# A change to a kernel

A Trainium2 kernel in raw Bass. Each change is traced through the code before it is run; then its result is given, and at the end why.

## The inputs

From the reference program:

~~~python
D_MODEL = 1024
BATCH = 1
SEQ = 256
DEPTH = 2
N_MIXERS = 2
D_FF = 2816
NORM_EPS = 1e-6
N_NORMS = 6
MACARON_WEIGHT = 0.5
GLA_HEADS = 4
GLA_DK = D_MODEL // 2
GLA_DV = D_MODEL
GLA_HK = GLA_DK // GLA_HEADS
GLA_HV = GLA_DV // GLA_HEADS
GLA_RANK = 16
GLA_GATE_NORMALIZER = 16.0
GLA_CHUNK = 64
GLA_IN = 2 * GLA_DK + 2 * GLA_DV + GLA_RANK
SSD_EXPAND = 2
SSD_DI = SSD_EXPAND * D_MODEL
SSD_HEADDIM = 64
SSD_HEADS = SSD_DI // SSD_HEADDIM
SSD_STATE = 128
SSD_GROUPS = 8
SSD_HPG = SSD_HEADS // SSD_GROUPS
SSD_CONV = 4
SSD_CHUNK = 64
SSD_CONV_DIM = SSD_DI + 2 * SSD_GROUPS * SSD_STATE
SSD_IN = SSD_DI + SSD_CONV_DIM + SSD_HEADS
kernel_name = 'hybrid_gla_ssd_macaron_sandwich'
_drawn_inputs = setup_inputs
def setup_inputs(seed: int = 0) -> dict:
    key = jax.random.key(seed)
    ks = jax.random.split(key, 20)
    f32 = jnp.float32
    n_gla = (DEPTH + 1) // 2
    n_ssd = DEPTH // 2
    def nrm(k, shape, scale):
        return jax.random.normal(k, shape, f32) * scale
    x = nrm(ks[0], (BATCH, SEQ, D_MODEL), 1.0)
    ffn_w_gate = nrm(ks[1], (DEPTH, 2, D_MODEL, D_FF), D_MODEL ** -0.5)
    ffn_w_up = nrm(ks[2], (DEPTH, 2, D_MODEL, D_FF), D_MODEL ** -0.5)
    ffn_w_down = nrm(ks[3], (DEPTH, 2, D_FF, D_MODEL), D_FF ** -0.5)
    norm_gain = 1.0 + nrm(ks[4], (DEPTH, N_NORMS, D_MODEL), 0.05)
    gla_w_in = nrm(ks[5], (n_gla, D_MODEL, GLA_IN), D_MODEL ** -0.5)
    gla_w_gk2 = nrm(ks[6], (n_gla, GLA_RANK, GLA_DK), GLA_RANK ** -0.5)
    gla_b_gk = nrm(ks[7], (n_gla, GLA_DK), 0.1)
    gla_norm = 1.0 + nrm(ks[8], (n_gla, GLA_DV), 0.05)
    gla_w_out = nrm(ks[9], (n_gla, GLA_DV, D_MODEL), GLA_DV ** -0.5)
    ssd_w_in = nrm(ks[10], (n_ssd, D_MODEL, SSD_IN), D_MODEL ** -0.5)
    ssd_conv_w = nrm(ks[11], (n_ssd, SSD_CONV, SSD_CONV_DIM), SSD_CONV ** -0.5)
    ssd_conv_b = nrm(ks[12], (n_ssd, SSD_CONV_DIM), 0.05)
    dt0 = jnp.exp(jax.random.uniform(ks[13], (n_ssd, SSD_HEADS), f32, math.log(1e-3), math.log(0.1)))
    ssd_dt_bias = dt0 + jnp.log(-jnp.expm1(-dt0))
    ssd_A_log = jnp.log(jax.random.uniform(ks[14], (n_ssd, SSD_HEADS), f32, 1.0, 16.0))
    ssd_D = 1.0 + nrm(ks[15], (n_ssd, SSD_HEADS), 0.1)
    ssd_norm = 1.0 + nrm(ks[16], (n_ssd, SSD_DI), 0.05)
    ssd_w_out = nrm(ks[17], (n_ssd, SSD_DI, D_MODEL), SSD_DI ** -0.5)
    return {'x': x, 'ffn_w_gate': ffn_w_gate, 'ffn_w_up': ffn_w_up, 'ffn_w_down': ffn_w_down,
            'norm_gain': norm_gain, 'gla_w_in': gla_w_in, 'gla_w_gk2': gla_w_gk2, 'gla_b_gk': gla_b_gk,
            'gla_norm': gla_norm, 'gla_w_out': gla_w_out, 'ssd_w_in': ssd_w_in, 'ssd_conv_w': ssd_conv_w,
            'ssd_conv_b': ssd_conv_b, 'ssd_dt_bias': ssd_dt_bias, 'ssd_A_log': ssd_A_log, 'ssd_D': ssd_D,
            'ssd_norm': ssd_norm, 'ssd_w_out': ssd_w_out}
def setup_inputs(seed=0):
    import zlib
    import numpy as np
    out = dict(_drawn_inputs(seed))
    spreads = {}
    factors = {}
    for name, (base, spread) in spreads.items():
        noise = np.random.default_rng([zlib.crc32(name.encode()), seed]).standard_normal(out[name].shape)
        drawn = base * np.exp(spread * noise) if base else spread * noise
        out[name] = __import__('jax').numpy.asarray(drawn.astype(out[name].dtype))
    for name, factor in factors.items():
        out[name] = (out[name] * factor).astype(out[name].dtype)
    return out
~~~

## The kernel

This version passes the check below. Parts that the changes do not touch are left out, as marked.

~~~python
from contextlib import ExitStack
import concourse.bass as bass
from concourse import mybir
ALU = mybir.AluOpType
ACT = mybir.ActivationFunctionType
F32 = mybir.dt.float32
F32R = mybir.dt.float32r
I32 = mybir.dt.int32
P = 128
T = 256
NT = T // P
D = 1024
# ... lines 13 to 16 left out
NF = D_FF // UW
EPS = 1e-6
CH = 64
HPG = 4
HD = 64
GLA_H = 4
GLA_RANK = 16
SSD_G = 8
SSD_H = 32
DI = 2048
CONV = 4
MAGIC = float(0x5F3759DF)
NEVER = -1.0e30
SLOT_P1, SLOT_P2, SLOT_P3, SLOT_O = 0, 1, 2, 3
# ... lines 31 to 37 stand in the diff
GROUP_COLS = HPG * T
PHASES = [("ffn", 0, 0), ("gla", 0, 0), ("ffn", 0, 1), ("ffn", 1, 0), ("ssd", 0, 0), ("ffn", 1, 1)]
NPH = len(PHASES)
# ... lines 41 to 46 left out
def out_unit(g, n, n0):
    if isinstance(g, int) and g == n - 1:
        return SLOT_P3, n + n0[SLOT_P3]
    return SLOT_O, g + n0[SLOT_O]
def used_before(phase, slot):
    return sum(uses_in(PHASES[q][0], slot) for q in range(phase))
# ... lines 53 to 62 left out
def gate_units_before(phase):
    return hidden_before(phase) + sum(PHASES[q][0] in PAIRED for q in range(phase))
# ... lines 65 to 70 left out
def pipeline(eng, n, body):
    body(0, True, False, False)
    body(1, True, True, False)
# ... lines 74 to 81 stand in the diff
    def __call__(self, ins):
        self.start(ins)
        self.wait()
    def start(self, ins):
        self.k += 1
        ins.then_inc(self.sem, 1)
    def wait(self):
        self.eng.wait_ge(self.sem, self.base + self.k)
    def body(self, i, start, per):
        self.before = self.base + self.k
        self.base, self.k = i * per + (self.before - start * per), 0
# ... lines 93 to 95 left out
def trunk(nc, x, ffn_w_gate, ffn_w_up, ffn_w_down, norm_gain, gla_w_in, gla_w_gk2, gla_b_gk,
          gla_norm, gla_w_out, ssd_w_in, ssd_conv_w, ssd_conv_b, ssd_dt_bias, ssd_A_log, ssd_D,
          ssd_norm, ssd_w_out, out):
    with ExitStack() as ctx:
        def sb(name, shape, dt=F32):
            return ctx.enter_context(nc.sbuf_tensor(name, shape, dt))
        def sem(name):
            return ctx.enter_context(nc.semaphore(name))
# ... lines 104 to 107 left out
        hT = sb("hT", [P, 2, 2, 2, T], F32R)
        exps = sb("exps", [P, SSD_G * GROUP_COLS])
# ... lines 110 to 114 left out
        fm = sb("fm", [P, 4, T])
        xdt = sb("xdt", [P, NT, 256])
        xw = sb("xw", [P, NT, 256])
        dx = sb("dx", [P, NT, 256])
        wm = sb("wm", [P, NT, HPG, P])
        zf = sb("zf", [P, NT, 256])
        zs = sb("zs", [P, NT, 256])
        vs = sb("vs", [P, NT, 256])
        yn = sb("yn", [P, NT, 256])
        dtw = sb("dtw", [P, KD, SSD_H])
        sw = sb("sw", [P, KD, 2, SSD_H], F32R)
        ident = sb("ident", [P, P])
        tri = sb("tri", [P, P])
        ones = sb("ones", [P, P])
        zr = sb("zr", [P, P], F32R)
        pcol = sb("pcol", [P, 2, P])
        xtok = scr[:, 0, 0:512].rearrange("p (t n) -> p t n", t=NT)
        st = scr[:, 0, 512:1280].rearrange("p (c n) -> p c n", c=3)
        bcb = scr[:, 0, 1280:1664]
# ... lines 134 to 139 left out
        cs_rows = nc.dram_tensor("cs_rows", (SSD_H, T), F32, kind="Internal").ap()
        hb = sb("hb", [P, 3, SSD_H])
        dtv = sb("dtv", [P, 8, NT, SSD_H])
        edl = sb("edl", [P, 4, SSD_H])
        sm = sb("sm", [P, 48])
        ps = ctx.enter_context(nc.psum_tensor("ps", [P, 8, 512], F32))
# ... lines 146 to 152 stand in the diff
            [sm[:, o + t:o + t + 1] for t in range(NT)] for o in (4, 6, 10, 12, 32, 34, 36, 38, 40, 42, 44))
        R, R2 = sm[:, 42:44], sm[:, 46:48]
        GAINED = scr[:, 1, D:2 * D], scr[:, 0, D:2 * D]
        DT, DA, CS, CSL, WST, CDEC, TA, TB = range(8)
        NEG = DA
        A, B, C, E = 4, 5, 6, 7
# ... lines 159 to 162 left out
        tile_mm = [sem(f"tile_mm{s}") for s in range(4)]
# ... lines 164 to 187 left out
        cs_copied, cs_stored, cs_causal, decay_done = (sem(n) for n in ("cs_copied", "cs_stored", "cs_causal", "decay_done"))
        cs_loaded = [sem(f"cs_loaded{g}") for g in range(SSD_G)]
        p1_out, p2_out, p3_out = sem("p1_out"), sem("p2_out"), sem("p3_out")
        conv_step, feat_done = sem("conv_step"), sem("feat_done")
        tok_T, tok_out, tok_mul = sem("tok_T"), sem("tok_out"), sem("tok_mul")
        e_mm, e_out, w_done = sem("e_mm"), sem("e_out"), sem("w_done")
        upd_mm, state_done = sem("upd_mm"), sem("state_done")
        in_mm, off_mm = sem("in_mm"), sem("off_mm")
# ... lines 196 to 201 stand in the diff
        @block.sync
        def _(sp):
# ... lines 204 to 376 left out
                def heads(ap, n):
                    return ap.rearrange("p t (h o) -> p t h o", o=1).broadcast_to([P, n, HPG, HD])
                def by_head(buf):
                    return buf[:, :, :].rearrange("p t (h d) -> p t h d", h=HPG)
# ... lines 381 to 413 left out
        def _(act):
            def hi(slot, count):
                act.wait_ge(loaded[slot], (count + 1) * 32)
                if not (isinstance(count, int) and count == 0):
                    act.wait_ge(tile_mm[slot], count * 2)
                act.activation(ws[:, slot, 0, :], raw[:, slot, :], ACT.Copy).then_inc(hi_done[slot], 1)
# ... lines 420 to 533 left out
                def body(u, down, par, early):
                    unit = u + units
                    hi(*down)
                    for q in range(3 if early else 2):
                        gate_up_hi(unit + 1, q)
                    for t in range(NT):
                        gate(unit, t, A)
                    hT_high(u + hiddens, 0, par)
                    hT_high(u + hiddens, 1, par)
                    for q in range(3 if early else 2, NQ):
                        gate_up_hi(unit + 1, q)
# ... lines 545 to 617 left out
            def ssd_start(n0):
# ... lines 619 to 636 left out
                for c in range(4):
                    act.wait_ge(conv_step, 12 if c > 1 else 6)
                    tile = c if c < 2 else 8 * c
                    act.activation(fm[:, c, :], ca[:, c, :], ACT.Silu, bias=pcol[:, 1, tile:tile + 1]).then_inc(feat_done, 1)
                tiles_out(SLOT_P3, n0[SLOT_P3], C, [zf[:, t, :] for t in range(2)], p3_out)
            def mixer(ph, kind, n):
                G = groups_before(kind)
# ... lines 644 to 653 stand in the diff
                                act.wait_ge(y_done, g - 1)
                            else:
                                act.wait_ge(y_out, 2 * (g - 1 + G))
                        act.wait_ge(p3_out if ssd else p2_out, 2 * (g - 1 + G) + 2)
                        act.activation(zs[:, :, :], zf[:, :, :], ACT.Silu).then_inc(zs_done, 1)
# ... lines 659 to 664 left out
                    def transposed(bank):
                        act.wait_ge(yT_mm, g - 2 + G + 1)
                        par = 0 if scan else 1
                        for j in range(2):
                            act.activation(hT[:, par, j, 0, :], ps[:, bank, j * T:(j + 1) * T], ACT.Copy,
                                           scale=pcol[:, 1, bass.ds(2 * g + (gain0 - 4 + j), 1)]).then_inc(yT_hi, 1)
# ... lines 671 to 681 left out
                    if proj:
                        hi(SLOT_P3, g + n0[SLOT_P3])
                        if ssd:
                            features_out(SLOT_P2, g + n0[SLOT_P2], g, 2, p2_out)
                        else:
                            tiles_out(SLOT_P2, g + n0[SLOT_P2], A, [zf[:, c, :] for c in range(2)], p2_out, RPRE)
# ... lines 688 to 699 stand in the diff
                        decays(g)
                    def feature(c):
                        act.wait_ge(conv_step, 12 * g + (12 if c > 1 else 6))
                        tile = 2 * g + c if c < 2 else g + 8 * c
                        act.activation(fm[:, c, :], ca[:, c, :], ACT.Silu,
                                       bias=pcol[:, 1, bass.ds(tile, 1)]).then_inc(feat_done, 1)
# ... lines 706 to 712 left out
                    if scan:
                        act.wait_ge(off_mm, g - 1 + G + 1)
                    if proj and ssd:
                        feature(3)
                    if scan:
                        if ssd:
                            act.wait_ge(y_done, g)
# ... lines 720 to 729 stand in the diff
            boundary(0)
            for ph, (kind, layer, which) in enumerate(PHASES):
                if kind == "ffn":
# ... lines 733 to 741 left out
        def _(dve):
            step = Links(dve, dve_step)
            def lo(slot, count):
                dve.wait_ge(hi_done[slot], count + 1)
                low_part(slot, slice(0, UNIT)).then_inc(lo_done[slot], 1)
# ... lines 747 to 762 left out
            def newton(y, mh, a, last):
                step(dve.scalar_tensor_tensor(out=a, in0=y, scalar=mh, in1=y, op0=ALU.mult, op1=ALU.mult))
                last(dve.scalar_tensor_tensor(out=y, in0=a, scalar=1.5, in1=y, op0=ALU.add, op1=ALU.mult))
# ... lines 766 to 808 left out
            def gate_up_lo(unit, q):
                dve.wait_ge(gu_hi, unit * 4 + (q + 1))
                c = slice(q * QW, (q + 1) * QW)
                dve.tensor_tensor(ws[:, 0:2, 1, c], raw[:, 0:2, c], ws[:, 0:2, 0, c].bitcast(F32),
                                  ALU.subtract).then_inc(gu_lo, 1)
# ... lines 814 to 822 left out
            def boundary(b):
# ... lines 824 to 841 left out
                if mixed:
# ... lines 843 to 852 left out
                    dve.tensor_tensor(sw[:, :, 1, 0:SSD_H], dtw[:, :, :], sw[:, :, 0, 0:SSD_H].bitcast(F32),
                                      ALU.subtract).then_inc(small_lo, 1)
                    x_low(b, 1, range(KD))
                    lo(SLOT_P2, used_before(b, SLOT_P2))
# ... lines 857 to 862 stand in the diff
                    x_low(b, 0, range(KD // 2, KD // 2 + 2))
                x_update(b, 1, 0)
                if b < NPH:
# ... lines 866 to 871 left out
            def ffn(ph):
# ... lines 873 to 972 left out
            def convolution(g, c0):
                for k in range(CONV - 1):
                    for j in range(2):
                        c = c0 + j
                        tile = 2 * g + c if c < 2 else g + 8 * c
                        src, tap = feat[:, c, k:k + T], pcol[:, 0, bass.ds(tile + 32 * k, 1)]
                        if k > 0:
                            dve.wait_ge(conv_step, 12 * g + (3 * c0 + 2 * k + j - 1))
                        dve.scalar_tensor_tensor(out=ca[:, c, :], in0=src, scalar=tap, in1=ca[:, c, :],
                                                 op0=ALU.mult, op1=ALU.add).then_inc(conv_step, 1)
# ... lines 983 to 1018 left out
            def mixer(ph, kind, n):
                G = groups_before(kind)
                n0 = first_use(ph)
                ssd = kind == "ssd"
                gain0 = GS0 if ssd else GG0
                def by_head(ap):
# ... lines 1025 to 1034 stand in the diff
                        for j in range(2):
                            dve.wait_ge(yT_hi, 2 * (g - 2 + G) + 2)
                            dve.scalar_tensor_tensor(out=hT[:, par, j, 1, :], in0=ps[:, bank, j * T:(j + 1) * T],
                                                     scalar=pcol[:, 1, bass.ds(2 * g + (gain0 - 4 + j), 1)],
                                                     in1=hT[:, par, j, 0, :].bitcast(F32), op0=ALU.mult,
                                                     op1=ALU.subtract).then_inc(yT_lo, 1)
                    if outp and (proj or not scan):
                        transposed(C)
                    if proj:
                        if ssd:
                            dve.wait_ge(p1_out, c0 + 2)
                            dve.wait_ge(feat_done, 4 * (g + G))
# ... lines 1047 to 1086 stand in the diff
                            dve.wait_ge(yT_mm, g - 1 + G)
                        if ssd:
                            dve.wait_ge(tok_mul, 4 * g)
                            dve.wait_ge(in_mm, g)
                            y_all = yn[:, :, :].rearrange("p t n -> p (t n)")
                            hs = bass.ds((g - 1) * HPG, HPG)
# ... lines 1093 to 1098 left out
                            dve.wait_ge(zs_done, g - 1 + G + 1)
                            dve.tensor_tensor(y_all, y_all, zs[:, :, :].rearrange("p t n -> p (t n)"), ALU.mult).then_inc(y_done, 1)
                        else:
                            dve.wait_ge(zs_done, g - 1 + G + 1)
                            for t in range(NT):
                                dve.wait_ge(y_sq, 2 * (g - 1 + G) + t + 1)
# ... lines 1105 to 1116 stand in the diff
                        ss = sm[:, 8:10]
                        if not ssd:
                            step(dve.tensor_tensor(sm[:, 24:26], ss, R2, ALU.mult))
# ... lines 1120 to 1123 left out
                        if ssd:
                            dve.wait_ge(y_done, g)
                        else:
# ... lines 1127 to 1133 stand in the diff
                per = SSD_STEPS if ssd else GLA_STEPS
                with dve.Fori(2, n - 1) as g:
                    step.body(g, 2, per)
# ... lines 1137 to 1144 stand in the diff
            for ph, (kind, layer, which) in enumerate(PHASES):
                if kind == "ffn":
                    ffn(ph)
# ... lines 1148 to 1156 left out
        def _(pe):
# ... lines 1158 to 1207 left out
            def token_tiles(slot, banks, tiles=(0, 1)):
                for t in tiles:
                    for k in range(KD):
                        for a, b in ((0, 0), (0, 1), (1, 0)):
                            mm = pe.matmul(ps[:, banks + t, 0:UW], xT[:, k, a, t * P:(t + 1) * P],
                                           ws[:, slot, b, k * UW:(k + 1) * UW],
                                           start=(k == 0 and a + b == 0), stop=(k == KD - 1 and a == 1),
                                           skip_group_check=True)
                    mm.then_inc(tile_mm[slot], 1)
# ... lines 1217 to 1221 left out
            def split(slot, count):
                pe.wait_ge(lo_done[slot], count + 1)
# ... lines 1224 to 1335 left out
            def ssd_start(ph, n0):
# ... lines 1337 to 1361 left out
                token_tiles(SLOT_P3, C)
            def mixer(ph, kind, n):
# ... lines 1364 to 1374 stand in the diff
                        if scan and not first:
                            pe.wait_ge(y_out, c0 - 2)
                        if scan:
                            pe.wait_ge(p2_out, c0)
                        feature_tiles(SLOT_P1, A)
                    def transpose_rows(bank):
                        pe.wait_ge(yn_done, 2 * (g - 2 + G) + 2)
                        for j in range(2):
                            for t in range(NT):
# ... lines 1384 to 1399 stand in the diff
                        transpose_rows(C)
# ... lines 1401 to 1414 stand in the diff
                        if ssd:
                            feature_tiles(SLOT_P2, A)
# ... lines 1417 to 1419 left out
                            open_banks()
                    if scan:
# ... lines 1422 to 1451 stand in the diff
                            pe.wait_ge(e_out, g)
                        if not ssd:
# ... lines 1454 to 1495 stand in the diff
                    pe.matmul(ps[:, 0, :].rearrange("p (o n) -> p o n", o=4), zr[:, :], zeros, start=True, stop=True,
                              skip_group_check=True)
            pe.wait_ge(consts, CONST_IDENT + 1)
            warm(5)
            pe.wait_ge(grow_in, 16)
            pe.transpose(ps[:, 3, 0:12 * KD], grow, ident[0:12 * KD, 0:12 * KD]).then_inc(gains_T, 1)
# ... lines 1502 to 1532 left out
~~~

## The check

Each version is built for the chip and then run in the instruction-level simulator with its race detector on. The run must end, and the outputs must be finite and agree with the reference within bounds. A version can fail by a data race, a semaphore race, a deadlock, NaN or inf, wrong values, a read of memory that it has not written, or a refusal by the build. The simulator fills memory that was never written with NaN and refuses most reads of bytes that still belong to an earlier tile.

## Change 1, to the kernel above

~~~diff
--- before.py
+++ after.py
@@ -31,7 +31,7 @@
 SLOT_DOWN = 2, 3
 NQ = 4
 QW = UNIT // NQ
-CONST_IDENT, CONST_EPS, CONST_ALL = 2, 5, 11
+CONST_IDENT, CONST_EPS, CONST_ALL = 2, 6, 12
 SSD_WEIGHTS = 4
 SSD_STEPS, GLA_STEPS = 15, 17
 MASKED_FIRST = 2
@@ -74,8 +74,6 @@
     with eng.Fori(2, n - 1) as g:
         body(g, True, True, True)
     body(n - 1, True, True, True)
-    body(n, False, True, True)
-    body(n + 1, False, False, True)
 class Links:
     def __init__(self, eng, sem):
         self.eng, self.sem, self.base, self.k = eng, sem, 0, 0
@@ -146,7 +144,7 @@
         grow = zf[0:12 * KD, 0, 0:P]
         JUNK = scr[:, 1, 0:D]
         NORMED = scr[:, 0, :].rearrange("p (t d) -> p t d", t=NT)
-        EPS_COL = {1.0: sm[:, 30:31], 0.5: sm[:, 31:32]}
+        EPS_COL = {1.0: sm[:, 30:31], 0.5: sm[:, 31:32], 1.0 / 16: sm[:, 28:29]}
         DUMMY = sm[:, 29:30]
         SS = [[sm[:, 2 * t + n:2 * t + n + 1] for n in range(2)] for t in range(NT)]
         SP, E0, ROOT, ROOTP, ME0, MH, RPOST, TMP, MHP, RPRE, TMPP = (
@@ -196,6 +194,8 @@
         y_done, y_sq, y_out, yn_done = sem("y_done"), sem("y_sq"), sem("y_out"), sem("yn_done")
         zs_done = sem("zs_done")
         yT_mm, yT_hi, yT_lo = sem("yT_mm"), sem("yT_hi"), sem("yT_lo")
+        in_first, y_tile, root_y = sem("in_first"), sem("y_tile"), sem("root_y")
+        tile0_T, tile0_hi, tile0_lo = sem("tile0_T"), sem("tile0_hi"), sem("tile0_lo")
         def gain_row(j):
             return norm_gain.rearrange("l n d -> (l n) d")[j:j + 1, :].broadcast_to([P, D])
         block = ctx.enter_context(nc.Block())
@@ -644,10 +644,63 @@
                 n0 = first_use(ph)
                 ssd = kind == "ssd"
                 gain0 = GS0 if ssd else GG0
+                def p3_tile(t, bank):
+                    act.wait_ge(tile_mm[SLOT_P3], (n - 1 + n0[SLOT_P3]) * 2 + t + 1)
+                    act.activation((zf if ssd else vs)[:, t, :], ps[:, bank, 0:T], ACT.Copy,
+                                   scale=1.0 if ssd else R2[:, t:t + 1]).then_inc(p3_out, 1)
+                def last_group():
+                    s, done = n - 1, 2 * (n - 1 + G)
+                    unit = gate_units_before(ph + 1)
+                    def gate_silu():
+                        act.wait_ge(p3_out if ssd else p2_out, done + 2)
+                        act.activation(zs[:, :, :], zf[:, :, :], ACT.Silu).then_inc(zs_done, 1)
+                    act.wait_ge(y_out, done)
+                    if not ssd:
+                        gate_silu()
+                    act.wait_ge(tok_T, s + G + 1)
+                    if ssd:
+                        act.wait_ge(tok_mul, 4 * s)
+                        act.activation(xtok[:, :, :].rearrange("p t n -> p (t n)"), ps[:, E, :], ACT.Copy).then_inc(tok_out, 1)
+                        act.wait_ge(e_mm, s + G + 1)
+                        act.activation(bcb[:, :], ps[:, B, 0:384], ACT.Copy).then_inc(e_out, 1)
+                    else:
+                        act.activation(xw[:, 0, 0:P], ps[:, E, 0:P], ACT.Copy).then_inc(tok_out, 1)
+                    for q in range(2):
+                        gate_up_hi(unit, q, ph + 1)
+                    p3_tile(1, A)
+                    if ssd:
+                        act.wait_ge(y_done, s)
+                        gate_silu()
+                    act.activation(DUMMY, EPS_COL[1.0], ACT.Sqrt)
+                    act.wait_ge(yT_mm, s + G)
+                    for j in range(2):
+                        act.activation(hT[:, 0, j, 0, :], ps[:, C, j * T:(j + 1) * T], ACT.Copy,
+                                       scale=pcol[:, 1, gain0 + 2 * (s - 1) + j:gain0 + 2 * (s - 1) + j + 1]).then_inc(yT_hi, 1)
+                    hi(*out_unit(s, n, n0))
+                    for q in range(2, NQ):
+                        gate_up_hi(unit, q, ph + 1)
+                    for t in range(NT):
+                        if ssd:
+                            act.wait_ge(y_tile, t + 1)
+                        elif t == 0:
+                            act.wait_ge(in_first, 1)
+                        else:
+                            act.wait_ge(off_mm, s + G + 1)
+                        act.activation(JUNK[:, t * 256:(t + 1) * 256], yn[:, t, :] if ssd else ps[:, A + t, 0:256],
+                                       ACT.Square, accum_out=sm[:, 8 + t:9 + t]).then_inc(y_sq, 1)
+                        act.wait_ge(y_sq, done + t + 1)
+                        act.activation(sm[:, 26 + t:27 + t], sm[:, 8 + t:9 + t], ACT.Sqrt, scale=1.0 if ssd else R2[:, t:t + 1],
+                                       bias=EPS_COL[1.0 / 16]).then_inc(root_y, 1)
+                    for t, made, bank, ready in ((0, (tile0_T, 2 if ssd else 1), C, tile0_hi), (1, (yT_mm, s + G + 1), E, yT_hi)):
+                        act.wait_ge(*made)
+                        for j in range(2):
+                            act.activation(hT[:, 1, j, 0, t * P:(t + 1) * P], ps[:, bank, j * P:(j + 1) * P], ACT.Copy,
+                                           scale=pcol[:, 1, gain0 + 2 * s + j:gain0 + 2 * s + j + 1]).then_inc(ready, 1)
                 def body(g, proj, scan, outp):
                     if not scan and not outp:
                         return
                     first = isinstance(g, int) and g == 1
+                    ahead = isinstance(g, int) and g == n - 1
                     if scan:
                         if not first:
                             if ssd:
@@ -688,12 +741,7 @@
                     if scan and ssd:
                         act.wait_ge(e_mm, g - 1 + G + 1)
                         act.activation(bcb[:, :], ps[:, C, 0:384], ACT.Copy).then_inc(e_out, 1)
-                    if scan and not proj:
-                        transposed(A)
-                    if isinstance(g, int) and g == n - 1:
-                        for q in range(NQ):
-                            gate_up_hi(gate_units_before(ph + 1), q, ph + 1)
-                    elif proj:
+                    if proj and not ahead:
                         hi(SLOT_P1, g + n0[SLOT_P1] + 1)
                         hi(SLOT_P2, g + n0[SLOT_P2] + 1)
                     if ssd and proj:
@@ -720,10 +768,13 @@
                         for t in range(NT):
                             act.activation(JUNK[:, t * 256:(t + 1) * 256], yn[:, t, :] if ssd else ps[:, A + t, 0:256],
                                            ACT.Square, accum_out=sm[:, 8 + t:9 + t]).then_inc(y_sq, 1)
-                    if proj:
+                    if ahead:
+                        p3_tile(0, C)
+                    elif proj:
                         tiles_out(SLOT_P3, g + n0[SLOT_P3], C, [(zf if ssd else vs)[:, t, :] for t in range(2)], p3_out,
                                   (1.0, 1.0) if ssd else [R2[:, t:t + 1] for t in range(2)])
                 pipeline(act, n, body)
+                last_group()
             act.dma_start(grow, norm_gain.rearrange("l n (k c) -> (l n k) c", c=P)).then_inc(grow_in, 16)
             act.dma_start(xres[:, 1, :], x[0, P:2 * P, :]).then_inc(x_in[1], 16)
             act.wait_ge(consts, CONST_EPS)
@@ -857,6 +908,8 @@
                     return
                 if b < NPH:
                     x_low(b, 0, range(KD // 2))
+                if b < NPH and PHASES[b - 1][0] != "ffn":
+                    gate_up_lo(gate_units_before(b), NQ - 1)
                 gained(b, 1, 1)
                 post_root(b, 1)
                 if b < NPH:
@@ -1025,10 +1078,98 @@
                     return ap.rearrange("p (h d) -> p h d", h=HPG)
                 def heads(ap, rows=P):
                     return ap.rearrange("p (h d) -> p h d", d=1).broadcast_to([rows, HPG, HD])
+                def decayed_scores(g, bank):
+                    if ssd:
+                        dve.wait_ge(e_out, g)
+                        cb = bcb[:, P:3 * P].rearrange("p (t i) -> p t i", t=2)
+                        dve.wait_ge(decay_done, g)
+                        decay = exps[:, bass.ds(g * GROUP_COLS - GROUP_COLS, GROUP_COLS)].rearrange("p (h t i) -> p h t i", h=HPG, t=NT)
+                        for t in range(NT):
+                            dve.tensor_tensor(wm[:, t, :, :], decay[:, :, t, :],
+                                              cb[:, t, :].rearrange("p (h i) -> p h i", h=1).broadcast_to([P, HPG, P]),
+                                              ALU.mult).then_inc(w_done, 1)
+                    else:
+                        dve.wait_ge(e_mm, g - 1 + G + 1)
+                        scores = ps[:, bank, 0:2 * P].rearrange("p (t i) -> p t i", t=2)
+                        past = tri[:, CH:P].rearrange("p (t i) -> p t i", t=1).broadcast_to([P, NT, CH])
+                        dve.tensor_tensor(wm[:, :, 0, CH:P], scores[:, :, CH:P], past, ALU.mult).then_inc(w_done, 1)
+                        past = tri[0:CH, 0:CH].rearrange("p (t i) -> p t i", t=1).broadcast_to([CH, NT, CH])
+                        dve.tensor_tensor(wm[0:CH, :, 0, 0:CH], scores[0:CH, :, 0:CH], past, ALU.mult).then_inc(w_done, 1)
+                def new_state(g):
+                    dve.wait_ge(upd_mm, G + g if ssd else g)
+                    dve.tensor_copy(st[:, 0, :], ps[:, E, 0:256]).then_inc(state_done, 1)
+                def last_group():
+                    s, done = n - 1, 2 * (n - 1 + G)
+                    out_slot = out_unit(s, n, n0)
+                    decayed_scores(n, B)
+                    if not ssd:
+                        lo(*out_unit(s - 1, n, n0))
+                    for j in range(2):
+                        dve.wait_ge(yT_hi, done)
+                        dve.scalar_tensor_tensor(out=hT[:, 0, j, 1, :], in0=ps[:, C, j * T:(j + 1) * T],
+                                                 scalar=pcol[:, 1, gain0 + 2 * (s - 1) + j:gain0 + 2 * (s - 1) + j + 1],
+                                                 in1=hT[:, 0, j, 0, :].bitcast(F32), op0=ALU.mult,
+                                                 op1=ALU.subtract).then_inc(yT_lo, 1)
+                    new_state(n)
+                    dve.wait_ge(yT_mm, s + G)
+                    hs = slice(s * HPG, n * HPG)
+                    y, mh, a = sm[:, 18:20], sm[:, 22:24], sm[:, 20:22]
+                    def gated(t):
+                        if ssd and t == 0:
+                            dve.wait_ge(tok_mul, 4 * n)
+                            dve.wait_ge(in_first, 2)
+                            step(dve.tensor_tensor(yn[:, 0, :], ps[:, A, 0:256], dx[:, 0, :], ALU.add))
+                        elif ssd:
+                            dve.wait_ge(off_mm, s + G + 1)
+                            step.start(dve.tensor_tensor(yn[:, 1, :], ps[:, B, 0:256], dx[:, 1, :], ALU.add))
+                            step(dve.tensor_tensor(by_head(vs[:, 1, :]), by_head(ps[:, B, 256:512]), heads(dtv[:, CDEC, 1, hs]),
+                                                   ALU.mult))
+                            step(dve.tensor_tensor(yn[:, 1, :], yn[:, 1, :], vs[:, 1, :], ALU.add))
+                        dve.wait_ge(zs_done, s + G + 1)
+                        if ssd:
+                            dve.tensor_tensor(yn[:, t, :], yn[:, t, :], zs[:, t, :], ALU.mult).then_inc(y_tile, 1)
+                        else:
+                            dve.wait_ge(y_sq, done + t + 1)
+                            dve.tensor_tensor(yn[:, t, :], ps[:, A + t, 0:256], zs[:, t, :], ALU.mult).then_inc(y_out, 1)
+                    def normed(t):
+                        c = slice(t, t + 1)
+                        dve.wait_ge(y_sq, done + t + 1)
+                        if ssd:
+                            step.start(dve.tensor_scalar(mh[:, c], sm[:, 8 + t:9 + t], -0.5, -128.0 * EPS, ALU.mult, ALU.add))
+                        else:
+                            step(dve.tensor_tensor(mh[:, c], sm[:, 8 + t:9 + t], R2[:, c], ALU.mult))
+                            step.start(dve.tensor_scalar(mh[:, c], mh[:, c], -0.5, -128.0 * EPS, ALU.mult, ALU.add))
+                        dve.wait_ge(root_y, (2 if ssd else 0) + t + 1)
+                        step(dve.reciprocal(y[:, c], sm[:, 26 + t:27 + t]))
+                        newton(y[:, c], mh[:, c], a[:, c], step)
+                        if ssd:
+                            dve.wait_ge(y_tile, t + 1)
+                        else:
+                            step(dve.tensor_tensor(y[:, c], y[:, c], R[:, c], ALU.mult))
+                            dve.wait_ge(y_out, done + t + 1)
+                        dve.tensor_scalar(yn[:, t, :], yn[:, t, :], y[:, c], 16.0, ALU.mult, ALU.mult).then_inc(yn_done, 1)
+                    def transposed(t):
+                        made, bank, ready = ((tile0_hi, 4 if ssd else 2), C, tile0_lo) if t == 0 else ((yT_hi, done + 2), E, yT_lo)
+                        dve.wait_ge(*made)
+                        for j in range(2):
+                            dve.scalar_tensor_tensor(out=hT[:, 1, j, 1, t * P:(t + 1) * P], in0=ps[:, bank, j * P:(j + 1) * P],
+                                                     scalar=pcol[:, 1, gain0 + 2 * s + j:gain0 + 2 * s + j + 1],
+                                                     in1=hT[:, 1, j, 0, t * P:(t + 1) * P].bitcast(F32), op0=ALU.mult,
+                                                     op1=ALU.subtract).then_inc(ready, 1)
+                    gated(0)
+                    gated(1)
+                    normed(0)
+                    normed(1)
+                    lo(*out_slot)
+                    transposed(0)
+                    transposed(1)
+                    for q in range(NQ - 1):
+                        gate_up_lo(gate_units_before(ph + 1), q)
                 def body(g, proj, scan, outp):
                     if not scan and not outp:
                         return
                     first = isinstance(g, int) and g == 1
+                    ahead = isinstance(g, int) and g == n - 1
                     c0 = g * 2 + 2 * G
                     def transposed(bank):
                         par = 0 if scan else 1
@@ -1047,40 +1188,21 @@
                             convolution(g, 0)
                         lo(SLOT_P3, g + n0[SLOT_P3])
                     if scan:
-                        if ssd:
-                            dve.wait_ge(e_out, g)
-                            cb = bcb[:, P:3 * P].rearrange("p (t i) -> p t i", t=2)
-                            dve.wait_ge(decay_done, g)
-                            decay = exps[:, bass.ds(g * GROUP_COLS - GROUP_COLS, GROUP_COLS)].rearrange("p (h t i) -> p h t i", h=HPG, t=NT)
-                            for t in range(NT):
-                                dve.tensor_tensor(wm[:, t, :, :], decay[:, :, t, :],
-                                                  cb[:, t, :].rearrange("p (h i) -> p h i", h=1).broadcast_to([P, HPG, P]),
-                                                  ALU.mult).then_inc(w_done, 1)
-                            dve.wait_ge(upd_mm, G + g)
-                            dve.tensor_copy(st[:, 0, :], ps[:, E, 0:256]).then_inc(state_done, 1)
-                        else:
-                            dve.wait_ge(e_mm, g - 1 + G + 1)
-                            scores = ps[:, C, 0:2 * P].rearrange("p (t i) -> p t i", t=2)
-                            past = tri[:, CH:P].rearrange("p (t i) -> p t i", t=1).broadcast_to([P, NT, CH])
-                            dve.tensor_tensor(wm[:, :, 0, CH:P], scores[:, :, CH:P], past, ALU.mult).then_inc(w_done, 1)
-                            past = tri[0:CH, 0:CH].rearrange("p (t i) -> p t i", t=1).broadcast_to([CH, NT, CH])
-                            dve.tensor_tensor(wm[0:CH, :, 0, 0:CH], scores[0:CH, :, 0:CH], past, ALU.mult).then_inc(w_done, 1)
-                    if scan and not proj:
-                        transposed(A)
-                    if isinstance(g, int) and g == n - 1:
-                        for q in range(2):
-                            gate_up_lo(gate_units_before(ph + 1), q)
-                    elif proj:
-                        lo(SLOT_P1, g + n0[SLOT_P1] + 1)
-                    if scan:
-                        if not ssd:
-                            dve.wait_ge(upd_mm, g)
-                            dve.tensor_copy(st[:, 0, :], ps[:, E, 0:256]).then_inc(state_done, 1)
-                    if proj:
-                        if ssd:
+                        decayed_scores(g, C)
+                        if ssd and ahead:
                             dve.wait_ge(p2_out, c0 + 2)
                             convolution(g, 2)
-                        else:
+                        if ssd:
+                            new_state(g)
+                    if proj and not ahead:
+                        lo(SLOT_P1, g + n0[SLOT_P1] + 1)
+                    if scan and not ssd:
+                        new_state(g)
+                    if proj:
+                        if ssd and not ahead:
+                            dve.wait_ge(p2_out, c0 + 2)
+                            convolution(g, 2)
+                        elif not ssd:
                             decayed(g, c0, (1, 3, 0))
                     if scan:
                         if not first:
@@ -1105,12 +1227,9 @@
                                 dve.tensor_tensor(yn[:, t, :], ps[:, A + t, 0:256], zs[:, t, :], ALU.mult).then_inc(y_out, 1)
                             if proj:
                                 decayed(g, c0, (2,))
-                    if isinstance(g, int) and g == n - 1:
-                        for q in range(2, NQ):
-                            gate_up_lo(gate_units_before(ph + 1), q)
-                    elif proj:
+                    if proj and not ahead:
                         lo(SLOT_P2, g + n0[SLOT_P2] + 1)
-                    elif scan:
+                    if ssd and ahead:
                         lo(*out_unit(g - 1, n, n0))
                     if scan:
                         dve.wait_ge(y_sq, 2 * (g - 1 + G) + 2)
@@ -1127,7 +1246,7 @@
                             dve.wait_ge(y_out, 2 * (g - 1 + G) + 2)
                         for t in range(NT):
                             dve.tensor_scalar(yn[:, t, :], yn[:, t, :], y[:, t:t + 1], None, ALU.mult).then_inc(yn_done, 1)
-                    if scan and proj:
+                    if scan and not ahead:
                         lo(*out_unit(g - 1, n, n0))
                 body(0, True, False, False)
                 body(1, True, True, False)
@@ -1137,8 +1256,7 @@
                     body(g, True, True, True)
                 step.after(n - 3, per)
                 body(n - 1, True, True, True)
-                body(n, False, True, True)
-                body(n + 1, False, False, True)
+                last_group()
             dve.wait_ge(consts, CONST_EPS)
             boundary(0)
             dve.wait_ge(consts, CONST_ALL)
@@ -1364,11 +1482,96 @@
                 G = groups_before(kind)
                 n0 = first_use(ph)
                 ssd = kind == "ssd"
+                def rows():
+                    if ssd:
+                        for t in range(NT):
+                            for j in range(2):
+                                o = (2 * t + j) * P
+                                mm = pe.transpose(ps[:, E, o:o + P], fm[:, j, t * P:(t + 1) * P], ident[:, :])
+                    else:
+                        mm = pe.transpose(ps[:, E, 0:P], fm[:, 3, 0:P], ident[:, :])
+                    mm.then_inc(tok_T, 1)
+                def scores(bank):
+                    if ssd:
+                        pe.transpose(ps[:, bank, 0:P], fm[:, 2, 0:P], ident[:, :])
+                        for t in range(NT):
+                            i = slice(t * P, (t + 1) * P)
+                            mm = pe.matmul(ps[:, bank, P + t * P:2 * P + t * P], fm[:, 2, i], fm[:, 3, i], start=True,
+                                           stop=True, skip_group_check=True)
+                    else:
+                        for c in range(4):
+                            i, r = slice(c * CH, (c + 1) * CH), slice((c % 2) * CH, (c % 2 + 1) * CH)
+                            mm = pe.matmul(ps[r, bank, c * CH:(c + 1) * CH], fm[:, 1, i], fm[:, 0, i], start=True, stop=True,
+                                           skip_group_check=True)
+                        for o, keys, queries in ((CH, 3, 1), (3 * CH, 2, 0)):
+                            mm = pe.matmul(ps[0:CH, bank, o:o + CH], fm[:, 3, keys * CH:(keys + 1) * CH],
+                                           fm[:, 2, queries * CH:(queries + 1) * CH], start=True, stop=True,
+                                           skip_group_check=True)
+                    mm.then_inc(e_mm, 1)
+                def update():
+                    keys, vals = (bcb[:, 0:P], xw[:, 0, :]) if ssd else (xw[:, 0, 0:P], vs[:, 0, :])
+                    pe.matmul(ps[:, E, 0:256], keys, vals, start=True, stop=True, skip_group_check=True).then_inc(upd_mm, 1)
+                def inside(t, bank, col):
+                    if not ssd:
+                        return pe.matmul(ps[:, A + t, 0:256], wm[:, t, 0, :], vs[:, t, :], start=True, stop=(t == 0),
+                                         skip_group_check=True)
+                    for h in range(HPG):
+                        o = col + h * HD
+                        mm = pe.matmul(ps[:, bank, o:o + HD], wm[:, t, h, :], xdt[:, t, h * HD:(h + 1) * HD],
+                                       start=True, stop=True, skip_group_check=True)
+                    return mm
+                def from_state(col):
+                    pe.matmul(ps[:, B, col:col + 256], fm[:, 3 if ssd else 2, P:2 * P], st[:, 0, :], start=ssd, stop=True,
+                              skip_group_check=True).then_inc(off_mm, 1)
+                def last_group():
+                    s, done = n - 1, 2 * (n - 1 + G)
+                    slot, count = out_unit(s, n, n0)
+                    before = out_unit(s - 1, n, n0)
+                    def tile_T(t, bank, ready):
+                        pe.wait_ge(yn_done, done + t + 1)
+                        for j in range(2):
+                            mm = pe.transpose(ps[:, bank, j * P:(j + 1) * P], yn[:, t, j * P:(j + 1) * P], ident[:, :])
+                        mm.then_inc(ready, 1)
+                    pe.wait_ge(p3_out, done + 1)
+                    pe.wait_ge(yn_done, done)
+                    for j in range(2):
+                        for t in range(NT):
+                            mm = pe.transpose(ps[:, C, j * T + t * P:j * T + (t + 1) * P], yn[:, t, j * P:(j + 1) * P], ident[:, :])
+                    mm.then_inc(yT_mm, 1)
+                    pe.wait_ge(tok_out, s + G + 1)
+                    if ssd:
+                        pe.wait_ge(e_out, n)
+                        pe.wait_ge(tok_mul, 4 * s + 1)
+                    update()
+                    if ssd:
+                        pe.wait_ge(tok_mul, 4 * s + 2)
+                    pe.wait_ge(w_done, done + 2)
+                    pe.wait_ge(p3_out, done + 2)
+                    inside(0, A, 0).then_inc(in_first, 1)
+                    inside(1, B, 0)
+                    pe.wait_ge(state_done, G + n if ssd else n)
+                    from_state(256 if ssd else 0)
+                    split(*before)
+                    pe.wait_ge(yT_lo, done)
+                    down_half(before[0], 0, 0, 0)
+                    down_half(before[0], 0, 0, 1)
+                    down_half(before[0], 0, 1, 0)
+                    tile_T(0, C, tile0_T)
+                    down_half(before[0], 0, 1, 1)
+                    split(slot, count)
+                    pe.wait_ge(tile0_lo, 4 if ssd else 2)
+                    down_half(slot, 1, 0, 0, last=True)
+                    tile_T(1, E, yT_mm)
+                    down_half(slot, 1, 0, 1, last=True)
+                    pe.wait_ge(yT_lo, done + 2)
+                    down_half(slot, 1, 1, 0, last=True)
+                    x_transposed(ph + 1, 0)
+                    down_half(slot, 1, 1, 1, last=True)
                 def body(g, proj, scan, outp):
                     if not scan and not outp:
                         return
                     first = isinstance(g, int) and g == 1
-                    last = not proj and not scan
+                    ahead = isinstance(g, int) and g == n - 1
                     c0 = g * 2 + 2 * G
                     if proj:
                         split(SLOT_P1, g + n0[SLOT_P1])
@@ -1384,16 +1587,13 @@
                                 mm = pe.transpose(ps[:, bank, j * T + t * P:j * T + (t + 1) * P],
                                                   yn[:, t, j * P:(j + 1) * P], ident[:, :])
                         mm.then_inc(yT_mm, 1)
-                    def add_output(o, tiles=(0, 1), last=False):
+                    def add_output(o):
                         slot, count = out_unit(o, n, n0)
                         split(slot, count)
                         pe.wait_ge(yT_lo, 2 * (o + G) + 2)
-                        par = 1 if isinstance(o, int) and o == n - 1 else 0
-                        for t in tiles:
-                            down_half(slot, par, t, 0, last=last)
-                            if last and t == 1:
-                                x_transposed(ph + 1, 0)
-                            down_half(slot, par, t, 1, last=last)
+                        for t in range(NT):
+                            for half in range(2):
+                                down_half(slot, 0, t, half)
                     if outp and (proj or not scan):
                         if scan:
                             pe.wait_ge(p3_out, c0)
@@ -1401,14 +1601,7 @@
                     if scan:
                         pe.wait_ge(feat_done, 4 * (g - 1 + G) + (2 if ssd else 4))
                         pe.wait_ge(p3_out, 2 * (g - 1 + G) + 2)
-                        for t in range(NT):
-                            if ssd:
-                                for j in range(2):
-                                    o = (2 * t + j) * P
-                                    mm = pe.transpose(ps[:, E, o:o + P], fm[:, j, t * P:(t + 1) * P], ident[:, :])
-                        if not ssd:
-                            mm = pe.transpose(ps[:, E, 0:P], fm[:, 3, 0:P], ident[:, :])
-                        mm.then_inc(tok_T, 1)
+                        rows()
                     if proj:
                         split(SLOT_P2, g + n0[SLOT_P2])
                         pe.wait_ge(p1_out, c0 + 2)
@@ -1422,30 +1615,9 @@
                         if outp and proj:
                             pe.wait_ge(yT_lo, 2 * (g - 2 + G) + 2)
                         pe.wait_ge(feat_done, 4 * (g - 1 + G) + 4)
-                        if ssd:
-                            pe.transpose(ps[:, C, 0:P], fm[:, 2, 0:P], ident[:, :])
-                            for t in range(NT):
-                                i = slice(t * P, (t + 1) * P)
-                                mm = pe.matmul(ps[:, C, P + t * P:2 * P + t * P], fm[:, 2, i], fm[:, 3, i], start=True,
-                                               stop=True, skip_group_check=True)
-                        else:
-                            for c in range(4):
-                                i, r = slice(c * CH, (c + 1) * CH), slice((c % 2) * CH, (c % 2 + 1) * CH)
-                                mm = pe.matmul(ps[r, C, c * CH:(c + 1) * CH], fm[:, 1, i], fm[:, 0, i], start=True, stop=True,
-                                               skip_group_check=True)
-                            for o, keys, queries in ((CH, 3, 1), (3 * CH, 2, 0)):
-                                mm = pe.matmul(ps[0:CH, C, o:o + CH], fm[:, 3, keys * CH:(keys + 1) * CH],
-                                               fm[:, 2, queries * CH:(queries + 1) * CH], start=True, stop=True,
-                                               skip_group_check=True)
-                        mm.then_inc(e_mm, 1)
+                        scores(C)
                     if outp and proj:
                         add_output(g - 2)
-                    elif last:
-                        add_output(n - 1, (0,), True)
-                        add_output(n - 2, (1,))
-                        add_output(n - 1, (1,), True)
-                    if scan and not proj:
-                        transpose_rows(A)
                     if scan:
                         pe.wait_ge(tok_out, g - 1 + G + 1)
                         if ssd:
@@ -1454,42 +1626,32 @@
                             pe.wait_ge(w_done, 2 * (g - 1 + G) + 2)
                         if ssd:
                             pe.wait_ge(tok_mul, 4 * (g - 1) + 2)
-                        if proj:
-                            pe.wait_ge(p2_out, c0 + 2)
+                        pe.wait_ge(p2_out, c0 + 2)
+                        update()
+                        pe.wait_ge(w_done, 2 * (g - 1 + G) + 2)
+                        inside(0, A, 0)
+                        mm = inside(1, A, 256)
                         if ssd:
-                            pe.matmul(ps[:, E, 0:256], bcb[:, 0:P], xw[:, 0, :], start=True, stop=True,
-                                      skip_group_check=True).then_inc(upd_mm, 1)
-                            pe.wait_ge(w_done, 2 * (g - 1 + G) + 2)
-                        else:
-                            pe.matmul(ps[:, E, 0:256], xw[:, 0, 0:P], vs[:, 0, :], start=True, stop=True,
-                                      skip_group_check=True).then_inc(upd_mm, 1)
-                        if not proj:
-                            pe.wait_ge(yT_lo, 2 * (g - 2 + G) + 2)
-                        if ssd:
-                            for t in range(NT):
-                                for h in range(HPG):
-                                    o = t * 256 + h * HD
-                                    mm = pe.matmul(ps[:, A, o:o + HD], wm[:, t, h, :], xdt[:, t, h * HD:(h + 1) * HD],
-                                                   start=True, stop=True, skip_group_check=True)
                             mm.then_inc(in_mm, 1)
-                            pe.wait_ge(state_done, G + g)
-                            pe.matmul(ps[:, B, 0:256], fm[:, 3, P:2 * P], st[:, 0, :], start=True, stop=True,
-                                      skip_group_check=True).then_inc(off_mm, 1)
-                        else:
-                            for t in range(NT):
-                                pe.matmul(ps[:, A + t, 0:256], wm[:, t, 0, :], vs[:, t, :], start=True, stop=(t == 0),
-                                          skip_group_check=True)
-                            pe.wait_ge(state_done, g)
-                            pe.matmul(ps[:, B, 0:256], fm[:, 2, P:2 * P], st[:, 0, :], start=False, stop=True,
-                                      skip_group_check=True).then_inc(off_mm, 1)
-                    if scan and not proj:
-                        add_output(n - 2, (0,))
-                    if proj:
+                        pe.wait_ge(state_done, G + g if ssd else g)
+                        from_state(0)
+                    if ahead:
+                        split(SLOT_P3, g + n0[SLOT_P3])
+                        pe.wait_ge(state_done, G + g if ssd else g)
+                        token_tiles(SLOT_P3, C, (0,))
+                        pe.wait_ge(feat_done, 4 * (g + G) + 2)
+                        rows()
+                        pe.wait_ge(y_out, 2 * (g - 1 + G) + 2)
+                        pe.wait_ge(feat_done, 4 * (g + G) + 4)
+                        scores(B)
+                        token_tiles(SLOT_P3, A - 1, (1,))
+                    elif proj:
                         split(SLOT_P3, g + n0[SLOT_P3])
                         if scan:
                             pe.wait_ge(state_done, G + g if ssd else g)
                         token_tiles(SLOT_P3, C)
                 pipeline(pe, n, body)
+                last_group()
             def warm(count):
                 zeros = zr[:, :].rearrange("p (o n) -> p o n", o=1).broadcast_to([P, 4, P])
                 for _ in range(count):
~~~

### Trace

1. Hunks in order:
 - `CONST_EPS` 5→6, `CONST_ALL` 11→12.
 - `pipeline` loses trips n and n+1.
 - `EPS_COL` gains key 1/16 at `sm[:, 28:29]`.
 - Six semaphores are added: `in_first`, `y_tile`, `root_y`, `tile0_T`, `tile0_hi`, `tile0_lo`.
 - ScalarE: `p3_tile`, `last_group`, and `ahead` for g = n-1. These touch `zf`/`vs`, `zs`, `xtok`, `bcb`, `xw`, `hT`, `sm[:, 26:28]` and banks A, B, C, E.
 - VectorE boundary: one `gate_up_lo` moves in. Mixer: helpers, `last_group`, `wm` from bank B, moved `lo` and convolution calls.
 - TensorE: `rows`, `scores`, `update`, `inside`, `from_state`, `last_group`, and an `ahead` block that starts the last group's transposes and scores.

2. Constants. `EPS_COL` grows from two entries to three, and both thresholds grow by one. Which value goes in? The Newton step uses mh = -0.5·ss - 128·EPS = -0.5·(ss + 256·EPS), so the root needs bias 256·EPS, which is EPS/(1/16)². Key 1.0 with EPS and key 0.5 with 4·EPS fit the same form. The final 16.0 factor is sqrt(256), applied in `normed`. The memset lines are left out, so their loop cannot be confirmed. Columns 26 to 28 do not meet the printed list (24:26, 29, 30, 31, 32 and up).

3. New counters, with GLA running first and SSD second. `in_first`: GLA makes 1, SSD 2; waits are 1 and 2. `root_y`: GLA waits 1, 2; SSD waits 3, 4. `y_tile` is SSD only: 1, 2. `tile0_T`: 1, 2. `tile0_hi` and `tile0_lo` rise by 2 per mixer: 2, 4. All waits match, and each counter has one incrementing engine.

4. Old counters. The body now makes `yT_mm` for groups 0..n-3, which is n-2. `last_group` adds group n-2 (s+G) and then tile 1 of group n-1 (s+G+1). `yT_hi` and `yT_lo` stand at `done` after group n-2 and `done + 2` at the end. `tile_mm[SLOT_P3]` receives one increment for each call with tiles (0,) and (1,), so `(n-1+n0)*2+t+1` is met in order. In SSD `y_done` and `in_mm` end one short, but printed waits in `last_group` use `y_done` s at most and never `in_mm` n. SSD's last `y_out` pair is gone too; no printed line wants it, and no later mixer exists.

5. Bank C. Group n-1's tile 0 projection goes to C after e_out and w_done of the earlier scores. ScalarE reads it in `p3_tile(0, C)`. Could the transposes overwrite it? `pe.wait_ge(p3_out, done + 1)` stands before them. `tile_T(0, C, tile0_T)` rewrites C only after `pe.wait_ge(yT_lo, done)`, when both readers have finished.

6. Bank A. `token_tiles(SLOT_P3, A - 1, (1,))` writes A-1+1 = A. Group n-2's results there were read before `y_out` reached 2*(g-1+G)+2, which TensorE waited for. `inside(0, A, 0)` follows `p3_out done + 2`, so ScalarE has read tile 1.

7. Bank B. `scores(B)` follows the same `y_out` wait. In SSD `e_out` n closes the bank's read before `inside(1, B, 0)`. In GLA `w_done done + 2` closes it. SSD puts `from_state` at columns 256:512 with start set; this clears bits and not data, by the Trainium skill's PSUM page, and the columns 0:256 are not accumulated again. GLA uses start=False at column 0 over `inside(1)`, so it adds. VectorE or ScalarE may read A while B is written, but those are different banks. In GLA, `y_sq` separates ScalarE's Square from VectorE's product on each bank.

8. Bank E. `rows()` follows `state_done` for g. `update()` follows `tok_out`. `tile_T(1, E, yT_mm)` follows `state_done` for n, waited earlier in the same queue. `rows` in GLA needs `fm[:, 3]` at feat_done +2; `decayed(g, c0, (1, 3, 0))` makes features 1 and 3 first. SSD needs features 0 and 1, again the first two.

9. SSD `update()` waits only for `tok_mul` 4s+1 where the body waits for +2. Is `xw` the first product? GpSimd's lines are left out. The body's single +2 covers both `xw` and `xdt`, and here +2 is still taken before `inside` reads `xdt`. The printed lines cannot show a fault, though this stays the thinnest margin.

10. SBUF rewrites. `xtok` waits for `tok_mul` 4s, `bcb` for e_mm, which follows the previous update in TensorE order and w_done. `zs` waits for y_done s in SSD and y_out `done` in GLA. `yn` in the last group waits for `yT_mm` s+G in VectorE before `gated(0)`. `wm` is rewritten after e_mm of n, issued after the earlier `inside`. `hT[:, 0]` is rewritten after add_output(n-3), ahead of the transposes in TensorE order. `sm[:, 8+t]` is rewritten after `in_first` or `y_tile`, both behind `yn_done`.

11. VectorE chain. `step.start` on `mh` is followed by `step(reciprocal)`, whose wait covers both. `newton` waits after each op. In SSD tile 1, the started sum and the `vs` product are both awaited before they are added. `yn` is scaled after `y_tile` or `y_out`, and after `y_sq` for ScalarE's read.

12. Weight order. `lo(*out_unit(n-2))` runs once: in body n-1 for SSD, in `last_group` for GLA. Out unit n-1 gets one `hi` and one `lo`. `gate_up_lo` runs three times in `last_group` and once in `boundary`, total 4.

13. Deadlock trial. ScalarE's Square of tile 0 needs `in_first`, which needs w_done, tok_out, p3_out, all earlier. VectorE's `new_state(n)` needs `update`, issued before `inside`. TensorE's `down_half(before...)` needs yT_lo `done`, done by VectorE ahead of `new_state`. `tile_T(1)` comes before `down_half` of tile 1, and `x_transposed` comes after `yT_lo done + 2`, when VectorE can go on to the boundary. For SSD's g = n-1, convolution(g, 2) precedes `new_state(g)`, and needs only `p2_out`, which TensorE's `update` awaits too. No cycle.

14. Forecast. Banks, counters and order close on printed lines. The riskiest new access is the last tile's projection in bank A together with `scores(B)`; the `y_out` wait at 2*(g-1+G)+2 and `p3_out done + 2` close it. What remains is the unseen order behind `tok_mul` 4s+1 and the constant setup. A pass is expected.

Verdict before the run: it passes the check (chance of passing: 77 in 100).

### Result

The version passed the check.

## Why change 1 passed

A near version deadlocked:

~~~text
DeadlockException: Deadlock detected!
simulate(): machine quiescent with 22 timeline(s) still parked — deadlock:
  core 0 I-1234: parked on SemWait { wait: SyncWait { sync_type: semaphore, id: 209, ant_name: Some("tile0_T"), wait_mode: sem_ge_imm, wait_value: Some(1), wait_reg: None }, receive_overhead_ns: 8 }
  core 0 I-220: parked on SemWait { wait: SyncWait { sync_type: semaphore, id: 111, ant_name: Some("lo_done3"), wait_mode: sem_ge_imm, wait_value: Some(8), wait_reg: None }, receive_overhead_ns: 0 }
[cut]
~~~

From that version to this one:

~~~diff
--- before.py
+++ after.py
@@ -1103,4 +1103,6 @@
                     out_slot = out_unit(s, n, n0)
                     decayed_scores(n, B)
+                    if not ssd:
+                        lo(*out_unit(s - 1, n, n0))
                     for j in range(2):
                         dve.wait_ge(yT_hi, done)
~~~

The easiest place to break was the low-part count for the output weights of group n-2 in the GLA mixer. On the last body trip VectorE skips the closing call, `if scan and not ahead:`, and the replacement there, `if ssd and ahead:`, serves SSD only. For GLA the one remaining maker is in `last_group`: `if not ssd:` `lo(*out_unit(s - 1, n, n0))`. With s = n-1 this is unit n-2, which `out_unit` places in `SLOT_O`, slot 3.

TensorE needs it: `split(*before)` waits `lo_done[slot]` for count + 1, and `tile_T(0, C, tile0_T)` stands behind that wait on the same queue.

The near version lacks just those two lines, and its run parked one wait on `lo_done3` at 8 and one on `tile0_T` at 1. They are likely the sync queue ahead of its next load into slot 3 and ScalarE at `act.wait_ge(*made)` in the first mixer, with TensorE's `split(*before)` waiting for the same count; the message names no engine. VectorE's later `lo(*out_slot)` serves `SLOT_P3`, so it cannot fill slot 3.

The deciding rule comes from the code: each `split` wait needs its own `lo`, issued where no wait ahead of it depends on that `split`. Here the `lo` precedes VectorE's `yT_hi` wait. The message confirms what its absence does. Behaviour on a chip: not run.

The trace in hindsight. The forecast was right. Step 12 decided it: it counted one `lo` of unit n-2 per mixer, "in body n-1 for SSD, in `last_group` for GLA", the very line the near version lacks. Step 13's deadlock trial did not follow `split(*before)`, and step 14 ranked another access as riskiest.

A false statement in step 13: `convolution(g, 2)` "needs only `p2_out`". For k > 0 it also waits on `conv_step`, first at 12g + 7, met by VectorE's own earlier increments, so no cycle follows.

Steps 2 and 9 rested on left-out lines (the constant setup, the order behind `tok_mul` 4s+1). Step 8 also leaned on the unprinted body of `decayed`. Step 14's "close on printed lines" is false for these. The pass settles them for the simulator only.

To carry over. When a software pipeline's drain trips are replaced by a hand-written tail that serves two kinds of mixer, count for each kind separately that every weight unit awaited by `split` gets exactly one `lo`, placed before any wait that depends on that `split`.
